# A change to a kernel

A Trainium2 kernel in Tile. Each change is traced through the code before it is run; then its result is given, and at the end why.

## The inputs

From the reference program:

~~~python
D_MODEL = 1024
BATCH = 1
SEQ = 2048
DEPTH = 1
CHUNK = 64
D_PLE = 256
BRANCH_W = 512
D_MIX = 3 * BRANCH_W
RWKV_HEADS = 8
RWKV_HEAD_DIM = BRANCH_W // RWKV_HEADS
DECAY_LORA = 64
ICLR_LORA = 64
RWKV_GN_EPS = 64e-5
S5_GROUP = 16
S5_GROUPS = BRANCH_W // S5_GROUP
S5_STATE = 64
LRU_BLOCKS = 8
LRU_BLOCK_DIM = BRANCH_W // LRU_BLOCKS
CONV_WIDTH = 4
LRU_C = 8.0
NORM_EPS = 1e-6
RWKV_SHIFT_W = 3 * BRANCH_W + DECAY_LORA + ICLR_LORA
SPLITS = [RWKV_SHIFT_W,
          RWKV_SHIFT_W + BRANCH_W,
          RWKV_SHIFT_W + 2 * BRANCH_W,
          RWKV_SHIFT_W + 3 * BRANCH_W,
          RWKV_SHIFT_W + 4 * BRANCH_W]
D_IN = RWKV_SHIFT_W + 5 * BRANCH_W
kernel_name = "hymba_rwkv7_s5_rglru_ple"
_first_inputs = setup_inputs
~~~

The reference program's inputs, by name, type and shape:

~~~text
x: float32 [1, 2048, 1024]
p: float32 [1, 1, 2048, 256]
norm_g: float32 [1, 1024]
w_in: float32 [1, 1024, 4224]
rwkv_mu: float32 [1, 1664]
rwkv_w0: float32 [1, 512]
rwkv_w2: float32 [1, 64, 512]
rwkv_a0: float32 [1, 512]
rwkv_a2: float32 [1, 64, 512]
rwkv_k_k: float32 [1, 512]
rwkv_k_a: float32 [1, 512]
rwkv_r_k: float32 [1, 8, 64]
rwkv_ln_w: float32 [1, 512]
rwkv_ln_b: float32 [1, 512]
s5_a_re: float32 [1, 32, 64]
s5_a_im: float32 [1, 32, 64]
s5_log_dt: float32 [1, 32]
s5_b_re: float32 [1, 32, 64, 16]
s5_b_im: float32 [1, 32, 64, 16]
s5_c_re: float32 [1, 32, 16, 64]
s5_c_im: float32 [1, 32, 16, 64]
s5_d: float32 [1, 512]
s5_glu_w: float32 [1, 512, 512]
s5_glu_b: float32 [1, 512]
lru_conv_w: float32 [1, 4, 512]
lru_conv_b: float32 [1, 512]
lru_wa: float32 [1, 8, 64, 64]
lru_ba: float32 [1, 512]
lru_wx: float32 [1, 8, 64, 64]
lru_bx: float32 [1, 512]
lru_lambda: float32 [1, 512]
w_out: float32 [1, 1536, 1024]
ple_w: float32 [1, 256, 1024]
ple_norm_g: float32 [1, 1024]
ple_gate_w: float32 [1, 1024, 1024]
final_norm_g: float32 [1024]
~~~

## The kernel

This version passes the check below. Parts that the changes do not touch are left out, as marked.

~~~python
import itertools
import math
from contextlib import ExitStack
import concourse.bass as bass
import concourse.tile as tile
from concourse import mybir
from concourse.masks import make_identity
from concourse._compat import with_exitstack
F32 = mybir.dt.float32
F32R = mybir.dt.float32r
I32 = mybir.dt.int32
AF = mybir.ActivationFunctionType
ALU = mybir.AluOpType
PSUM = bass.MemoryType.PSUM
DRAM = bass.MemoryType.DRAM
P = 128
D = 1024
W = 512
HALF = 1024
TB = 512
C = 64
NCH = TB // C
KD = D // P
CT = W // P
T5 = 8
EPS = 1e-6
GN_EPS = 64e-5
DECAY = math.exp(-0.5)
TWO_PI = 2.0 * math.pi
MAGIC = 12582912.0
O_K, O_V, O_LORA = 512, 1024, 1536
O_GRW, O_U, O_GS5, O_X, O_GLRU = 1664, 2176, 2688, 3200, 3712
@with_exitstack
def hymba_layer(ctx: ExitStack, tc: tile.TileContext, x, p, norm_g, w_in,
# ... lines 35 to 39 left out
    V, A, G, T = nc.vector, nc.scalar, nc.gpsimd, nc.tensor
    SEQ = x.shape[1]
    NH = SEQ // HALF
    NBLK = HALF // TB
    NT = SEQ // P
    NC5 = SEQ // T5
    x2, out2, p2d = x[0], out[0], p[0, 0]
    dram = ctx.enter_context(tc.tile_pool(name="dram", bufs=1, space=DRAM))
    const = ctx.enter_context(tc.tile_pool(name="const", bufs=1))
    psum = ctx.enter_context(tc.tile_pool(name="psum", bufs=2, space=PSUM))
    Yd = dram.tile([NT, P, 8, P], F32, name="Yd")
    Ys = dram.tile([NT, P, 4, P], F32, name="Ys")
    Hd = dram.tile([SEQ, D], F32, name="Hd")
    Ud = dram.tile([W, T5, NC5], F32, name="Ud")
    Gd = dram.tile([CT, P, SEQ], F32, name="Gd")
    Zd = dram.tile([W, T5, NC5], F32, name="Zd")
    def pmm(bufs=3):
        return psum.tile([P, 512], F32, tag="mm", name="ps_mm", bufs=bufs)
    def pprep():
        return psum.tile([P, 512], F32, tag="prep", name="ps_prep", bufs=2)
    def plate():
        return psum.tile([P, 512], F32, tag="late", name="ps_late", bufs=1)
    def tt(out, a, b, op):
        V.tensor_tensor(out=out, in0=a, in1=b, op=op)
    def mul(out, a, b):
        tt(out, a, b, ALU.mult)
    def add(out, a, b):
        tt(out, a, b, ALU.add)
    def sub(out, a, b):
        tt(out, a, b, ALU.subtract)
    def ts(out, a, s1, op0, s2=None, op1=None):
        if op1 is None:
            V.tensor_scalar(out=out, in0=a, scalar1=s1, scalar2=None, op0=op0)
        else:
            V.tensor_scalar(out=out, in0=a, scalar1=s1, scalar2=s2, op0=op0, op1=op1)
    def stt(out, a, s, b, op0, op1):
        V.scalar_tensor_tensor(out=out, in0=a, scalar=s, in1=b, op0=op0, op1=op1)
    def act(out, in_, func, scale=1.0, bias=0.0):
        A.activation(out=out, in_=in_, func=func, scale=scale, bias=bias)
    def split(hi, lo, raw, src):
        nc.sync.dma_start(out=raw, in_=src)
        A.copy(out=hi, in_=raw)
        sub(lo, raw, hi.bitcast(F32))
    def rsqrt(pool, v, n, tag):
        y = pool.tile([P, n], F32, tag=tag + "y", name=tag + "y", bufs=2)
        G.tensor_tensor(out=y, in0=v, in1=mhalf.broadcast_to([P, n]), op=ALU.pow)
        return y
    ident = const.tile([P, P], F32, name="ident")
    make_identity(nc, ident)
    mhalf = const.tile([P, 1], F32, name="mhalf")
    G.memset(mhalf, -0.5)
    def select(t, pattern, cm, base, op, fill):
        G.affine_select(out=t, in_=t, pattern=pattern, compare_op=op, fill=fill, base=base, channel_multiplier=cm)
    blk = const.tile([P, P], F32, name="blk")
# ... lines 94 to 96 left out
    sel = const.tile([P, 2], F32, name="sel")
# ... lines 98 to 100 left out
    cmask = const.tile([P, TB], F32, name="cmask")
    G.memset(cmask, 1.0)
    G.memset(cmask.rearrange("p (c t) -> p c t", t=C)[:, :, 0:1], 0.0)
    cen = const.tile([P, 64], F32, name="cen")
    add(cen, ident[:, 0:64], ident[:, 64:128])
    ts(cen, cen, 1.0 / 64, ALU.subtract)
    gm = const.tile([P, P], F32, name="gm")
    G.memset(gm, 1.0)
    for r in range(2):
        for q, op in ((0, ALU.is_gt), (1, ALU.is_ge)):
            select(gm[64 * r:64 * r + 64, 64 * q:64 * q + 64], [[1, 64]], -1, 0, op, 0.0)
    xi0 = const.tile([P, 8, 32], F32, name="xi0")
    V.memset(xi0, 0.0)
    V.tensor_reduce(out=xi0[:, 0, 0:4], in_=ident.rearrange("p (j q) -> p q j", q=4), op=ALU.add, axis=mybir.AxisListType.X)
    for i in range(1, 8):
        V.tensor_copy(out=xi0[:, i, 4 * i:4 * i + 4], in_=xi0[:, 0, 0:4])
    rows = []
    with tc.tile_pool(name="setup", bufs=1) as sp:
        stage = sp.tile([P, P], F32, name="stage")
        V.memset(stage, 0.0)
        off = {}
        def row(name, ap, n):
            off[name] = (sum(r[1] for r in rows), n)
            rows.append((name, n))
            o = off[name][0]
            nc.sync.dma_start(out=stage[o:o + n, :], in_=ap)
# ... lines 127 to 135 left out
        T.transpose(out=pst[:, 0:P], in_=stage, identity=ident)
        pc = const.tile([P, P], F32, name="pc")
        V.tensor_copy(out=pc, in_=pst[:, 0:P])
    def col(name, i, n=1):
        o = off[name][0] + i
        return pc[:, o:o + n]
    dc = const.tile([P, 64], F32, name="dc")
# ... lines 143 to 150 left out
    with tc.tile_pool(name="spl", bufs=1) as sp:
        lam = col("lam", 0, 4)
        e = sp.tile([P, 4], F32, name="e")
        s = sp.tile([P, 4], F32, name="s")
        s2 = sp.tile([P, 4], F32, name="s2")
        pl = sp.tile([P, 4], F32, name="pl")
        act(e, lam, AF.Abs)
        act(e, e, AF.Exp, scale=-1.0)
        ts(s, e, 2.0, ALU.add)
        V.reciprocal(out=s, in_=s)
# ... lines 161 to 167 left out
        ts(e, lam, -1.0, ALU.mult, 0.0, ALU.max)
        stt(pl, pl, 2.0, e, ALU.mult, ALU.add)
        ts(dc[:, o_sp:o_sp + 4], pl, 8.0, ALU.mult)
        ts(dc[:, o_sm:o_sm + 4], pl, -8.0, ALU.mult)
    def dcol(o, i):
        return dc[:, o + i:o + i + 1]
    wla = const.tile([P, W], F32, name="wla")
    nc.sync.dma_start(out=wla[0:64], in_=rwkv_w2[0])
    nc.sync.dma_start(out=wla[64:128], in_=rwkv_a2[0])
    carry = const.tile([P, 13], F32, name="carry")
    V.memset(carry, 0.0)
    lru_tail = const.tile([P, 4, 3], F32, name="lru_tail")
    V.memset(lru_tail, 0.0)
    lru_h = const.tile([P, 4], F32, name="lru_h")
    V.memset(lru_h, 0.0)
    s_carry = const.tile([P, 4, 64], F32, name="s_carry")
    V.memset(s_carry, 0.0)
    rws, xws = ExitStack(), ExitStack()
    rf = rws.enter_context(tc.tile_pool(name="rf", bufs=1, side="right", reuse_waits="tile"))
    rz = rws.enter_context(tc.tile_pool(name="rz", bufs=1, side="right", reuse_waits="tile"))
    rv = rws.enter_context(tc.tile_pool(name="rv", bufs=1, side="right", reuse_waits="tile"))
    rw = rws.enter_context(tc.tile_pool(name="rw", bufs=1, side="right", reuse_waits="tile"))
    rl = rws.enter_context(tc.tile_pool(name="rl", bufs=1, side="right", reuse_waits="tile"))
    LATE = {"kkr", "gr", "tm", "kb", "uv", "p0", "dl", "bon", "g2", "tc", "pt", "sd"}
    def pool_of(tag):
        return rl if tag in LATE else rf if tag == "tf" else rw
    wpool = xws.enter_context(tc.tile_pool(name="wpool", bufs=2, side="left", reuse_waits="tile"))
    xpool = xws.enter_context(tc.tile_pool(name="xpool", bufs=1, side="left", reuse_waits="tile"))
    def ring(tag, bufs):
        return lambda name: pool_of(tag).tile([P, TB], F32, tag=tag, name=name, bufs=bufs)
    tmp_f, tmp_p, tmp_c = ring("tf", 8), ring("tp", 6), ring("tc", 3)
    def load_xn(half):
        xh, xl = {}, {}
        for blk_i in range(NBLK):
            t0 = half * HALF + blk_i * TB
            xt = {}
            ss = rw.tile([P, 8], F32, tag="xss", name="xss", bufs=2)
            for q in range(4):
                for n in range(2):
                    xt[q, n] = tmp_f("xt")
                    nc.sync.dma_start(out=xt[q, n], in_=x2[t0 + q * P:t0 + (q + 1) * P, n * 512:(n + 1) * 512])
                    junk = pmm()
                    A.activation(out=junk, in_=xt[q, n], func=AF.Square, accum_out=ss[:, 4 * n + q:4 * n + q + 1])
            sv = rw.tile([P, 4], F32, tag="xsv", name="xsv", bufs=2)
            add(sv, ss[:, 0:4], ss[:, 4:8])
            ts(sv, sv, 1.0 / D, ALU.mult, EPS, ALU.add)
            rs = rsqrt(rw, sv, 4, "xr")
            for q in range(4):
                for n in range(2):
                    ts(xt[q, n], xt[q, n], rs[:, q:q + 1], ALU.mult)
            for k in range(KD):
                ps = pmm()
                for q in range(4):
                    T.transpose(out=ps[:, q * P:(q + 1) * P], in_=xt[q, k // 4][:, (k % 4) * P:(k % 4 + 1) * P],
                                identity=ident)
                h = xpool.tile([P, TB], F32R, tag=f"xh{k}_{blk_i}", name="xh")
                l = xpool.tile([P, TB], F32R, tag=f"xl{k}_{blk_i}", name="xl")
                act(h, ps, AF.Copy, scale=col("norm_g", k))
                stt(l, ps, col("norm_g", k), h.bitcast(F32), ALU.mult, ALU.subtract)
                xh[k, blk_i], xl[k, blk_i] = h, l
        return xh, xl
    w_v = w_in[0].rearrange("(k p) n -> p k n", p=P)
    def load_w(c0):
        hi = wpool.tile([P, KD, P], F32R, tag="whi", name="whi", bufs=2)
        lo = wpool.tile([P, KD, P], F32R, tag="wlo", name="wlo", bufs=2)
        for j in range(2):
            raw = wpool.tile([P, KD // 2, P], F32, tag="raw", name="wraw", bufs=3)
            ks = slice(j * KD // 2, (j + 1) * KD // 2)
            split(hi[:, ks], lo[:, ks], raw, w_v[:, ks, c0:c0 + P])
        return hi, lo
    def inproj(xn, w, blk_i):
        xh, xl = xn
        hi, lo = w
        ps = pmm()
        for k in range(KD):
            T.matmul(out=ps, lhsT=hi[:, k], rhs=xh[k, blk_i], start=(k == 0), stop=False)
            T.matmul(out=ps, lhsT=lo[:, k], rhs=xh[k, blk_i], start=False, stop=False)
            T.matmul(out=ps, lhsT=hi[:, k], rhs=xl[k, blk_i], start=False, stop=(k == KD - 1))
        return ps
    def shift(dst, ps, i):
        act(dst, ps, AF.Copy, scale=dcol(o_mu1, i))
        stt(dst[:, 0:1], carry[:, i:i + 1], col("mu", i), dst[:, 0:1], ALU.mult, ALU.add)
        stt(dst[:, 1:TB], ps[:, 0:TB - 1], col("mu", i), dst[:, 1:TB], ALU.mult, ALU.add)
        V.tensor_copy(out=carry[:, i:i + 1], in_=ps[:, TB - 1:TB])
    def gate2(g, ps):
        act(g, ps, AF.Tanh, scale=0.5)
        stt(g, g, 1.0, ps, ALU.add, ALU.mult)
        return g
    def spill_y(y, dst, ct, t0):
        nc.sync.dma_start(out=dst[t0 // P:t0 // P + 4, :, ct, :].rearrange("a c t -> c a t"),
                          in_=y.rearrange("c (a t) -> c a t", t=P))
    def lora(xn):
        w = load_w(O_LORA)
        zl = rz.tile([P, HALF], F32, tag="zl", name="zl", bufs=1)
        for b in range(NBLK):
            z = zl[:, b * TB:(b + 1) * TB]
            shift(z, inproj(xn, w, b), 12)
            act(z[0:64], z[0:64], AF.Tanh)
        return zl
    def rwkv_prep(hp, half, b, z, zl):
        k, r, v = z
        t0 = b * TB
        def wt(tag, shape=None, bufs=1):
            if shape is None:
                return tmp_p(tag)
            return pool_of(tag).tile(shape, F32, tag=tag, name=tag, bufs=bufs)
        ch = lambda t: t.rearrange("p (c t) -> p c t", t=C)
        ps, psa = pprep(), pprep()
        T.matmul(out=ps, lhsT=wla[0:64, hp * P:(hp + 1) * P], rhs=zl[0:64, t0:t0 + TB], start=True, stop=True)
        T.matmul(out=psa, lhsT=wla[64:128, hp * P:(hp + 1) * P], rhs=zl[64:128, t0:t0 + TB], start=True, stop=True)
        s = wt("s")
        act(s, ps, AF.Tanh, scale=0.5, bias=dcol(o_w0, hp))
        ts(s, s, 1.0, ALU.add)
        psl = wt("psl")
        V.tensor_tensor_scan(out=psl, data0=cmask, data1=s, initial=0.0, op0=ALU.mult, op1=ALU.add)
        ep = wt("ep", [P, NCH, C + 1])
        einv = wt("einv")
        V.memset(ep[:, :, 0:1], 1.0)
        act(ep[:, :, 1:C + 1], ch(psl), AF.Exp, scale=-0.5 * DECAY)
        act(einv, psl, AF.Exp, scale=0.5 * DECAY)
        dl = wt("dl", [P, NCH], 2)
        V.tensor_copy(out=dl, in_=ep[:, :, C])
        ta = wt("ta")
        act(ta, psa, AF.Tanh, scale=0.5, bias=dcol(o_a0, hp))
        kk = wt("kk")
        act(kk, k, AF.Copy, scale=col("k_k", hp))
        sq = wt("sq")
        act(sq, kk, AF.Square)
        psn = pprep()
        T.matmul(out=psn[0:2], lhsT=sel, rhs=sq, start=True, stop=True)
        nrow = wt("nrow")
        A.copy(out=nrow[0:2], in_=psn[0:2])
        nd = dram.tile([2, 2, NCH, 32], F32, tag="nd", name="nd", bufs=2)
        for bl in range(2):
            nc.sync.dma_start(out=nd[:, bl], in_=nrow[0:2].rearrange("h (c b t) -> h b c t", b=2, t=32)[:, bl])
        inv = wt("inv", [P, 32], 2)
        nc.sync.dma_start(out=inv, in_=nd.rearrange("h b c t -> (h b c) t").unsqueeze(1).broadcast_to([32, 4, 32]))
        ts(inv, inv, 1e-24, ALU.max)
        V.reciprocal(out=inv, in_=inv)
        kkr = wt("kkr", [P, NCH, 2, C], 2)
        mul(kkr[:, :, 0], ch(kk), ep[:, :, 0:C])
        mul(kkr[:, :, 1], ch(r), ep[:, :, 1:C + 1])
        km = wt("km")
        ts(km, ta, dcol(o_ka2, hp), ALU.mult, dcol(o_ka1, hp), ALU.add)
        mul(km, km, k)
        b2 = wt("b2")
        stt(b2, ta, 1.0, kk, ALU.add, ALU.mult)
        bk = wt("bk", [P, NCH, 2, C])
        for h in range(2):
            hs = slice(64 * h, 64 * h + 64)
            stt(bk[hs, :, h], ch(b2)[hs], 0.5, ch(einv)[hs], ALU.mult, ALU.mult)
            mul(bk[hs, :, 1 - h], ch(km)[hs], ch(einv)[hs])
        stt(r, r, col("r_k", hp), km, ALU.mult, ALU.mult)
        psq = pprep()
        T.matmul(out=psq, lhsT=blk, rhs=r, start=True, stop=True)
        bon = wt("bon", [P, TB], 2)
        mul(bon, psq, v)
        gk = wt("gk", [P, NCH, 2, C], 1)
        gr = wt("gr", [P, NCH, 2, C], 2)
        gd = wt("gd", [P, NCH, 32], 1)
        for dst, j in ((gk, 0), (gr, 1)):
            for h in range(2):
                hs = slice(64 * h, 64 * h + 64)
                ps = pprep()
                for c in range(NCH):
                    T.matmul(out=ps[:, c * C:(c + 1) * C], lhsT=bk[hs, c].rearrange("p a t -> p (a t)"),
                             rhs=kkr[hs, c, j], start=True, stop=True)
                for bl in range(2 if j == 0 else 0):
                    g = slice(64 * h + 32 * bl, 64 * h + 32 * bl + 32)
                    A.copy(out=gd[g], in_=ch(ps)[g, :, 32 * bl:32 * bl + 32])
                mul(dst[:, :, h], ch(ps), gm[:, j * C:(j + 1) * C].unsqueeze(1).broadcast_to([P, NCH, C]))
        kb = wt("kb", [P, NCH, P], 1)
        for q in range(2):
            ps = plate()
            for c in range(4):
                T.transpose(out=ps[:, c * P:(c + 1) * P], in_=bk[:, 4 * q + c].rearrange("p a t -> p (a t)"),
                            identity=ident)
            A.copy(out=kb[:, 4 * q:4 * q + 4], in_=ps.rearrange("p (c t) -> p c t", t=P))
        uv = wt("uv", [P, NCH, 2, C], 2)
        psv = plate()
        for c in range(NCH):
            for h in range(2):
                hs, os = slice(64 * h, 64 * h + 64), slice(64 * (1 - h), 64 * (1 - h) + 64)
                T.matmul(out=psv[os, c * C:(c + 1) * C], lhsT=v[hs, c * C:(c + 1) * C], rhs=cen[hs],
                         start=True, stop=True, tile_position=(64 * h, 64 * (1 - h)))
        for h in range(2):
            os = slice(64 * (1 - h), 64 * (1 - h) + 64)
            A.copy(out=uv[os, :, h], in_=ch(psv)[os])
        psp = plate()
        for c in range(NCH):
            for h in range(2):
                o = 64 * (1 - h)
                T.matmul(out=psp[64 * h:64 * h + 64, c * C:(c + 1) * C], lhsT=gk[o:o + 64, c, h],
                         rhs=uv[o:o + 64, c, h], start=True, stop=True, tile_position=(o, 64 * h))
        p0 = wt("p0", [P, NCH, C], 1)
        A.copy(out=p0, in_=ch(psp))
        ms = wt("ms", [P, 32, 32])
        V.transpose(out=ms.rearrange("p s t -> p t s"),
                    in_=gd.rearrange("p c t -> p t c").unsqueeze(3).broadcast_to([P, 32, NCH, 4]))
        xs = wt("xs", [P, 8, 32])
        mul(xs, xi0, inv.unsqueeze(1).broadcast_to([P, 8, 32]))
        for o, n in ((0, 16), (16, 15)):
            mul(ms[:, o:o + n, o + 1:32], ms[:, o:o + n, o + 1:32], inv[:, o + 1:32].unsqueeze(1).broadcast_to([P, n, 31 - o]))
        for st in range(31):
            ni, n = st // 4 + 1, 31 - st
            tmp = wt("stmp", [P, 8, 32], 2)
            mul(tmp[:, 0:ni, 0:n], xs[:, 0:ni, st:st + 1].broadcast_to([P, ni, n]),
                ms[:, st:st + 1, st + 1:32].broadcast_to([P, ni, n]))
            sub(xs[:, 0:ni, st + 1:32], xs[:, 0:ni, st + 1:32], tmp[:, 0:ni, 0:n])
        tn = wt("stmp", [P, 8, 32], 2).rearrange("p i (c q) -> p i c q", q=4)
        V.transpose(out=tn.rearrange("p i c q -> p i (c q)"), in_=xs)
        tm = wt("tm", [P, NCH, C], 1)
        for h in range(2):
            V.memset(tm[64 * h + 32:64 * h + 64, :, 0:32], 0.0)
            for bl in range(2):
                g = slice(64 * h + 32 * bl, 64 * h + 32 * bl + 32)
                V.transpose(out=tm[g, :, 32 * bl:32 * bl + 32], in_=tn[g].rearrange("p i c q -> p c i q"))
        psc = plate()
        for c in range(NCH):
            for h in range(2):
                o = 64 * h
                T.matmul(out=psc[o + 32:o + 64, 32 * c:32 * c + 32], lhsT=gk[o:o + 32, c, h, 32:64],
                         rhs=tn[o:o + 32, :, c], start=True, stop=True, tile_position=(o, o + 32))
        qn = wt("stmp", [P, 8, 32], 2)
        for h in range(2):
            hs = slice(64 * h + 32, 64 * h + 64)
            A.copy(out=qn[hs], in_=psc[hs, 0:256].rearrange("p (c t) -> p c t", t=32))
        psd = plate()
        for c in range(NCH):
            for h in range(2):
                o = 64 * h
                T.matmul(out=psd[o:o + 32, 32 * c:32 * c + 32], lhsT=qn[o + 32:o + 64, c],
                         rhs=tm[o + 32:o + 64, c, 32:64], start=True, stop=True, tile_position=(o + 32, o))
        for h in range(2):
            hs = slice(64 * h, 64 * h + 32)
            act(tm[hs, :, 32:64], psd[hs, 0:256].rearrange("p (c t) -> p c t", t=32), AF.Copy, scale=-1.0)
        return kkr, gr, tm, kb, uv, p0, dl, bon
    def rwkv_chain(hp, half, b, q_, g2):
        kkr, gr, tm, kb, uv, p0, dl, bon = q_
        def wt(tag, shape=None, bufs=1):
            if shape is None:
                return tmp_c(tag)
            return pool_of(tag).tile(shape, F32, tag=tag, name=tag, bufs=bufs)
        sa = tmp_c("sa").rearrange("p (a b) -> p a b", b=C)
        V.tensor_copy(out=sa[:, 0], in_=s_carry[:, hp])
        for c in range(NCH):
            ps = psum.tile([P, 512], F32, tag="chain", name="ps_chain", bufs=1)
            for h in range(2):
                hs = slice(64 * h, 64 * h + 64)
                T.matmul(out=ps[hs, 0:64], lhsT=kkr[hs, c, 0], rhs=sa[hs, c], start=True, stop=True,
                         tile_position=(64 * h, 64 * h))
            pt = wt("pt", [P, C], 2)
            add(pt, ps[:, 0:64], p0[:, c])
            for h in range(2):
                hs = slice(64 * h, 64 * h + 64)
                T.matmul(out=ps[hs, 64:128], lhsT=tm[hs, c], rhs=pt[hs], start=True, stop=True,
                         tile_position=(64 * h, 64 * h))
            for h in range(2):
                hs = slice(64 * h, 64 * h + 64)
                ts(uv[hs, c, h], ps[hs, 64:128], -1.0, ALU.mult)
            sd = wt("sd", [P, C], 2)
            act(sd, sa[:, c], AF.Copy, scale=dl[:, c:c + 1])
            for h in range(2):
                hs = slice(64 * h, 64 * h + 64)
                T.matmul(out=ps[hs, 128:192], lhsT=kb[:, c, 64 * h:64 * h + 64], rhs=uv[:, c, h], start=True, stop=True,
                         tile_position=(0, 64 * h))
            dst = sa[:, c + 1] if c + 1 < NCH else s_carry[:, hp]
            stt(dst, ps[:, 128:192], dl[:, c:c + 1], sd, ALU.mult, ALU.add)
        psy = psum.tile([P, 512], F32, tag="y", name="ps_y", bufs=1)
        for c in range(NCH):
            for h in range(2):
                hs = slice(64 * h, 64 * h + 64)
                T.matmul(out=psy[hs, c * C:(c + 1) * C], lhsT=sa[hs, c], rhs=kkr[hs, c, 1], start=(c == 0), stop=False,
                         tile_position=(64 * h, 64 * h), skip_group_check=True)
        for c in range(NCH):
            for h in range(2):
                hs = slice(64 * h, 64 * h + 64)
                T.matmul(out=psy[hs, c * C:(c + 1) * C], lhsT=uv[:, c, h], rhs=gr[:, c, h], start=False,
                         stop=True, tile_position=(0, 64 * h), skip_group_check=True)
        rst = wt("rst")
        act(rst, psy, AF.Square)
        psr = plate()
        T.matmul(out=psr, lhsT=blk, rhs=rst, start=True, stop=True)
        rst = wt("rst")
        act(rst, psr, AF.Ln, scale=1.0 / 64, bias=gneps)
        act(rst, rst, AF.Exp, scale=-0.5)
        mul(rst, psy, rst)
        stt(rst, rst, col("ln_w", hp), bon, ALU.mult, ALU.add)
        stt(rst, rst, col("ln_b", hp), g2, ALU.add, ALU.mult)
        spill_y(rst, Yd, hp, half * HALF + b * TB)
    gneps = const.tile([P, 1], F32, name="gneps")
    V.memset(gneps, GN_EPS)
    def rwkv_in(hp, xn):
        zs = [[], []]
        for nm, o, i in (("k", O_K, 4 + hp), ("r", 0, hp), ("v", O_V, 8 + hp)):
            w = load_w(o + hp * P)
            for b in range(NBLK):
                z = (rv if nm == "v" else rz).tile([P, TB], F32, tag="z" + nm, name="z" + nm, bufs=ZB[nm])
                shift(z, inproj(xn, w, b), i)
                zs[b].append(z)
        return zs
    def rwkv_gate(hp, xn):
        w = load_w(O_GRW + hp * P)
        return [gate2(rl.tile([P, TB], F32, tag="g2", name="g2", bufs=2), inproj(xn, w, b)) for b in range(NBLK)]
    ZB = {"k": 2, "r": 2, "v": 3}
    def lru(ct, half, xn):
        def wt(tag, shape=None, bufs=1):
            if shape is None:
                return tmp_f(tag)
            return pool_of(tag).tile(shape, F32, tag=tag, name=tag, bufs=bufs)
        w = load_w(O_X + ct * P)
        wg = load_w(O_GLRU + ct * P)
        wab = rz.tile([P, 2, P], F32, tag="wab", name="wab", bufs=1)
        V.memset(wab, 0.0)
        for q, src in ((0, lru_wa), (1, lru_wx)):
            for b in range(2):
                nc.sync.dma_start(out=wab[64 * b:64 * b + 64, q, 64 * b:64 * b + 64], in_=src[0, 2 * ct + b])
        for b in range(NBLK):
            ps = inproj(xn, w, b)
            xc = wt("xc")
            act(xc, ps, AF.Identity, scale=col("conv_w", 12 + ct), bias=col("conv_b", ct))
            for j in range(3):
                n = 3 - j
                cw = col("conv_w", 4 * j + ct)
                stt(xc[:, n:TB], ps[:, 0:TB - n], cw, xc[:, n:TB], ALU.mult, ALU.add)
                stt(xc[:, 0:n], lru_tail[:, ct, j:3], cw, xc[:, 0:n], ALU.mult, ALU.add)
            V.tensor_copy(out=lru_tail[:, ct], in_=ps[:, TB - 3:TB])
            g2 = gate2(tmp_f("g2"), inproj(xn, wg, b))
            psr, psi = pmm(), pmm()
            T.matmul(out=psr, lhsT=wab[:, 0], rhs=xc, start=True, stop=True)
            T.matmul(out=psi, lhsT=wab[:, 1], rhs=xc, start=True, stop=True)
            r_ = wt("lr")
            act(r_, psr, AF.Sigmoid, bias=col("ba", ct))
            ti = wt("li")
            act(ti, psi, AF.Tanh, scale=0.5, bias=dcol(o_bx, ct))
            th = wt("lth")
            act(th, r_, AF.Tanh, scale=dcol(o_sp, ct))
            a = wt("la")
            act(a, r_, AF.Exp, scale=dcol(o_sm, ct))
            act(r_, a, AF.Square)
            stt(th, r_, 1.0, th, ALU.add, ALU.mult)
            act(th, th, AF.Sqrt, scale=0.25)
            stt(ti, ti, 1.0, xc, ALU.add, ALU.mult)
            mul(ti, ti, th)
            h = wt("lh")
            V.tensor_tensor_scan(out=h, data0=a, data1=ti, initial=lru_h[:, ct:ct + 1], op0=ALU.mult, op1=ALU.add)
            V.tensor_copy(out=lru_h[:, ct:ct + 1], in_=h[:, TB - 1:TB])
            mul(h, h, g2)
            spill_y(h, Yd, 4 + ct, half * HALF + b * TB)
    def s5_in(ct, half, xn):
        w = load_w(O_U + ct * P)
        wg = load_w(O_GS5 + ct * P)
        for b in range(NBLK):
            t0 = half * HALF + b * TB
            ps = inproj(xn, w, b)
            us = tmp_f("us").rearrange("p (j c) -> p j c", j=T5)
            A.copy(out=us, in_=ps.rearrange("p (c j) -> p j c", j=T5))
            nc.sync.dma_start(out=Ud[ct * P:(ct + 1) * P, :, t0 // T5:(t0 + TB) // T5], in_=us)
            psg = inproj(xn, wg, b)
            g2 = gate2(tmp_f("g2"), psg)
            nc.sync.dma_start(out=Gd[ct, :, t0:t0 + TB], in_=g2)
    def fill(i, half, xn):
        f, j = ((lru, 0), (lru, 2), (s5_in, 0), (s5_in, 2))[i // 2]
        f(j + i % 2, half, xn)
    for half in range(NH):
        xn = load_xn(half)
        zl = lora(xn)
        zs = rwkv_in(0, xn)
        for hp in range(4):
            pre = rwkv_prep(hp, half, 0, zs[0], zl)
            fill(2 * hp, half, xn)
            g2 = rwkv_gate(hp, xn)
            rwkv_chain(hp, half, 0, pre, g2[0])
            pre = rwkv_prep(hp, half, 1, zs[1], zl)
            if hp < 3:
                zs = rwkv_in(hp + 1, xn)
            fill(2 * hp + 1, half, xn)
            rwkv_chain(hp, half, 1, pre, g2[1])
    xws.close()
    rws.close()
    def split_rows(pool, src, rows_, nm, stage):
        hs_, ls_ = [], []
        for k in rows_:
            l = pool.tile([P, D], F32R, name=f"{nm}l{k}")
            h = pool.tile([P, D], F32R, name=f"{nm}h{k}")
            split(h, l, stage(), src[k * P:(k + 1) * P])
            hs_.append(h)
            ls_.append(l)
        return hs_, ls_
    def mm3(ps, a_h, a_l, b_h, b_l, n):
        nk = len(b_h)
        ns = slice(n * 512, (n + 1) * 512)
        for k in range(nk):
            T.matmul(out=ps, lhsT=a_h[:, k], rhs=b_h[k][:, ns], start=(k == 0), stop=False)
            T.matmul(out=ps, lhsT=a_l[:, k], rhs=b_h[k][:, ns], start=False, stop=False)
            T.matmul(out=ps, lhsT=a_h[:, k], rhs=b_l[k][:, ns], start=False, stop=(k == nk - 1))
    def split_y(pool, src, i, n, scale):
        yr = hq.tile([P, n, P], F32, tag="ht", name="yr", bufs=3)
        nc.sync.dma_start(out=yr, in_=src[i])
        yl = pool.tile([P, n, P], F32R, tag="yl", name="yl", bufs=2)
        yh = pool.tile([P, n, P], F32R, tag="yh", name="yh", bufs=2)
        act(yh, yr, AF.Copy, scale=scale)
        stt(yl, yr, scale, yh.bitcast(F32), ALU.mult, ALU.subtract)
        return yh, yl
    s5c, ow = ExitStack(), ExitStack()
    sc = s5c.enter_context(tc.tile_pool(name="s5c", bufs=1, side="left", reuse_waits="tile"))
    wp = ow.enter_context(tc.tile_pool(name="wp", bufs=1, side="left", reuse_waits="tile"))
    hq = ctx.enter_context(tc.tile_pool(name="hq", bufs=1, side="right", reuse_waits="tile"))
    wq = ctx.enter_context(tc.tile_pool(name="wq", bufs=1, side="right", reuse_waits="tile"))
    gwp = ctx.enter_context(tc.tile_pool(name="gwp", bufs=1, side="right", reuse_waits="tile"))
    def stage_q():
        return hq.tile([P, D], F32, tag="ht", name="st", bufs=3)
    woh, wol = split_rows(wp, w_out[0], (0, 1, 2, 3, 8, 9, 10, 11), "wo", stage_q)
    def o1a(i):
        ht = hq.tile([P, D], F32, tag="ht", name="ht", bufs=3)
        nc.sync.dma_start(out=ht, in_=x2[i * P:(i + 1) * P])
        yh, yl = split_y(wq, Yd, i, 8, 0.5)
        for n in range(2):
            ps = pmm()
            mm3(ps, yh, yl, woh, wol, n)
            add(ht[:, n * 512:(n + 1) * 512], ps, ht[:, n * 512:(n + 1) * 512])
        nc.sync.dma_start(out=Hd[i * P:(i + 1) * P], in_=ht)
    glw = []
    for j in range(2):
        l = gwp.tile([P, 2, W], F32R, tag="g4", name="gll", bufs=4)
        h = gwp.tile([P, 2, W], F32R, tag="g4", name="glh", bufs=4)
# ... lines 594 to 596 left out
    def o1a_next(n):
        for _ in range(n):
            i = next(todo, None)
            if i is not None:
                o1a(i)
    NG = 32
    ar = sc.tile([P, NG], F32, name="ar")
    ai = sc.tile([P, NG], F32, name="ai")
    al = sc.tile([P, NG], F32, name="al")
    thp = sc.tile([P, NG], F32, name="thp")
    rho = sc.tile([P, NG], F32, name="rho")
    fr = sc.tile([P, NG], F32, name="fr")
    wr = sc.tile([P, NG], F32, name="wr")
    wi = sc.tile([P, NG], F32, name="wi")
    pr = sc.tile([P, 9, NG], F32, name="pr")
    pi = sc.tile([P, 9, NG], F32, name="pi")
    prd = sc.tile([P, T5, NG], F32, name="prd")
    pid = sc.tile([P, T5, NG], F32, name="pid")
    tmps = [sc.tile([P, NG], F32, name=f"stm{i}") for i in range(8)]
    t0_, t1_, t2_, t3_, t4_, t5_, t6_, t7_ = tmps
    st32 = sc.tile([NG, 2, P], F32, name="st32")
# ... lines 618 to 620 left out
    ps = pprep()
    T.transpose(out=ps[:, 0:NG], in_=st32[:, 0], identity=ident[0:NG, 0:NG])
    T.transpose(out=ps[:, NG:2 * NG], in_=st32[:, 1], identity=ident[0:NG, 0:NG])
    V.tensor_copy(out=ar, in_=ps[:, 0:NG])
    V.tensor_copy(out=ai, in_=ps[:, NG:2 * NG])
    nc.sync.dma_start(out=t0_, in_=s5_log_dt.broadcast_to([P, NG]))
    act(t0_, t0_, AF.Exp)
    mul(al, ar, t0_)
    mul(thp, ai, t0_)
    act(t1_, al, AF.Tanh, scale=0.5)
    ts(t2_, t1_, -1.0, ALU.mult, 1.0, ALU.add)
    V.reciprocal(out=t2_, in_=t2_)
    stt(t1_, t1_, 2.0, t2_, ALU.mult, ALU.mult)
    ts(t2_, thp, 1.0 / TWO_PI, ALU.mult, MAGIC, ALU.add)
    ts(t2_, t2_, MAGIC, ALU.subtract)
    for cst in (6.28125, 0.0019353071693331003, TWO_PI - 6.28125 - 0.0019353071693331003):
        stt(thp, t2_, -cst, thp, ALU.mult, ALU.add)
    ts(thp, thp, 3.1415925, ALU.min, -3.1415925, ALU.max)
    act(t3_, thp, AF.Sin)
    act(t4_, thp, AF.Sin, scale=0.5)
    mul(t4_, t4_, t4_)
    ts(t5_, t4_, -2.0, ALU.mult, 1.0, ALU.add)
# ... lines 643 to 650 left out
    mul(t7_, t1_, t5_)
    stt(t7_, t4_, -2.0, t7_, ALU.mult, ALU.add)
    mul(t2_, ar, ar)
    mul(t0_, ai, ai)
    add(t2_, t2_, t0_)
    V.reciprocal(out=t2_, in_=t2_)
# ... lines 657 to 675 left out
        V.tensor_copy(out=prd[:, b], in_=pr[:, 7 - b])
        V.tensor_copy(out=pid[:, b], in_=pi[:, 7 - b])
    ip = sc.tile([P, 2 * P + 16], F32, name="ip")
    V.tensor_copy(out=ip[:, 0:P], in_=ident)
    V.tensor_copy(out=ip[:, P:P + 64], in_=ident[:, 64:128])
    ts(ip[:, P + 64:2 * P], ident[:, 0:64], -1.0, ALU.mult)
    dm = sc.tile([P, 16], F32, name="dm")
    V.tensor_copy(out=dm, in_=ident[:, 112:128])
    ramp = sc.tile([P, NC5], F32, name="ramp")
    G.iota(ramp, pattern=[[1, NC5]], base=1, channel_multiplier=0, allow_small_or_imprecise_dtypes=True)
    db = sc.tile([P, W], F32, name="db")
    nc.sync.dma_start(out=db, in_=s5_d.broadcast_to([P, W]))
    bb1 = sc.tile([P, NG, 16], F32, name="bb1")
    bb2 = sc.tile([P, NG, 16], F32, name="bb2")
    q1 = sc.tile([P, CT, P], F32, name="q1")
    q2 = sc.tile([P, CT, P], F32, name="q2")
    s5t = ExitStack()
    st_ = s5t.enter_context(tc.tile_pool(name="s5t", bufs=1, side="right", reuse_waits="tile"))
    b1 = st_.tile([P, NG, 16], F32, name="b1")
    b2 = st_.tile([P, NG, 16], F32, name="b2")
    bre, bim = (a[0].rearrange("g p h -> p g h") for a in (s5_b_re, s5_b_im))
    for dst, a, b in ((b1, bre, bim), (b2, bim, bre)):
# ... lines 698 to 700 left out
    def bc(t):
        return t.unsqueeze(2).broadcast_to([P, NG, 16])
    bt = st_.tile([P, NG, 16], F32, name="bt")
# ... lines 704 to 709 left out
    cst_ = st_.tile([P, CT, 3, 64], F32, name="cst_")
# ... lines 711 to 714 left out
    V.tensor_copy(out=cst_[:, :, 2], in_=cst_[:, :, 0])
    for j, dst in ((0, q1), (1, q2)):
        ps = pprep()
# ... lines 718 to 720 left out
        V.tensor_copy(out=dst, in_=ps.rearrange("p (a b) -> p a b", b=P))
# ... lines 722 to 725 left out
    sw = s5s.enter_context(tc.tile_pool(name="s5w", bufs=1, side="right", reuse_waits="tile"))
    S4 = [P, 8, 16, T5]
    def s5_batch(ct):
        gs = slice(8 * ct, 8 * ct + 8)
        def wt(tag, shape, bufs=1):
            return sw.tile(shape, F32, tag=tag, name=tag, bufs=bufs)
# ... lines 732 to 740 left out
        def pw(a):
            return a[:, :, gs].rearrange("p m g -> p g m").unsqueeze(3).broadcast_to(zt)
# ... lines 743 to 774 left out
        A.copy(out=tb, in_=tj.rearrange("p j g h -> p g h j"))
        for q4 in range(2):
# ... lines 777 to 785 left out
            for g2 in (2 * q4, 2 * q4 + 1):
                zs = wt("zs", [P, 2, NC5], 2)
                psy = psum.tile([P, 2, 256], F32, tag=("late", "chain", "y")[g2 % 3], name="ps_s5y", bufs=1)
# ... lines 789 to 819 left out
    fa = ctx.enter_context(tc.tile_pool(name="fa", bufs=1, side="right", reuse_waits="tile"))
    glu = ExitStack()
    gp = glu.enter_context(tc.tile_pool(name="glu", bufs=1, side="right", reuse_waits="tile"))
    for b in range(SEQ // TB):
        zg, zh, zl = [], [], []
        for ct in range(CT):
            z = gp.tile([P, T5, TB // T5], F32, tag=f"zg{ct}", name="zg", bufs=1)
            nc.sync.dma_start(out=z, in_=Zd[ct * P:(ct + 1) * P, :, b * TB // T5:(b + 1) * TB // T5])
            zv = z.rearrange("p j c -> p c j")
            h = gp.tile([P, TB], F32R, tag=f"zh{ct}", name="zh", bufs=1)
            l = gp.tile([P, TB], F32R, tag=f"zl{ct}", name="zl", bufs=1)
# ... lines 831 to 835 left out
        for ct in range(CT):
# ... lines 837 to 843 left out
            g2 = gp.tile([P, TB], F32, tag="g2", name="g2s", bufs=2)
            nc.sync.dma_start(out=g2, in_=Gd[ct, :, b * TB:(b + 1) * TB])
            tq = gp.tile([P, TB], F32, tag="tq", name="tq", bufs=1)
# ... lines 847 to 852 left out
        if b == 0:
            wsh, wsl = split_rows(fa, w_out[0], range(4, 8), "ws", lambda: fa.tile([P, D], F32, tag="st", name="st", bufs=1))
# ... lines 855 to 857 left out
    fw = ctx.enter_context(tc.tile_pool(name="fw", bufs=1, side="left", reuse_waits="tile"))
    fp = ctx.enter_context(tc.tile_pool(name="fp", bufs=1, side="right", reuse_waits="tile"))
    stages = itertools.cycle([(fa, "st"), (fp, "hr")])
    def stage_f():
        pool, tag = next(stages)
        return pool.tile([P, D], F32, tag=tag, name="st", bufs=1)
    pwh, pwl = split_rows(fw, ple_w[0], range(2), "pw", stage_f)
    gwh, gwl = split_rows(fw, ple_gate_w[0], range(KD), "pg", stage_f)
    png = fp.tile([P, D], F32, name="png")
    nc.sync.dma_start(out=png, in_=ple_norm_g.broadcast_to([P, D]))
    fng = fp.tile([P, D], F32, name="fng")
    nc.sync.dma_start(out=fng, in_=final_norm_g.unsqueeze(0).broadcast_to([P, D]))
    def stage_a(i):
        pt = fa.tile([P, 256], F32, tag="pt", name="pt", bufs=1)
        nc.sync.dma_start(out=pt, in_=p2d[i * P:(i + 1) * P])
        ps = pprep()
        for k in range(2):
            T.transpose(out=ps[:, k * P:(k + 1) * P], in_=pt[:, k * P:(k + 1) * P], identity=ident)
        ph = fa.tile([P, 2, P], F32R, tag="ph", name="ph", bufs=2)
        pl = fa.tile([P, 2, P], F32R, tag="pl", name="pl", bufs=2)
        psx = ps[:, 0:256].rearrange("p (k t) -> p k t", t=P)
        A.copy(out=ph, in_=psx)
        sub(pl, psx, ph.bitcast(F32))
        hr = hq.tile([P, D], F32, tag="ht", name="hr", bufs=3) if i % 3 < 2 else fp.tile([P, D], F32, tag="hr", name="hr", bufs=1)
# ... lines 882 to 888 left out
    def stage_b(i, ph, pl, hr):
        hh = fp.tile([P, KD, P], F32R, tag="hh", name="hh", bufs=2)
        hl = fp.tile([P, KD, P], F32R, tag="hl", name="hl", bufs=2)
# ... lines 892 to 899 left out
        e = gwp.tile([P, D], F32, tag="g4", name="e", bufs=4)
        se = fp.tile([P, 2], F32, tag="se", name="se", bufs=2)
        for n in range(2):
# ... lines 903 to 906 left out
            junk = fp.tile([P, 512], F32, tag="junk", name="fj", bufs=1)
            A.activation(out=junk, in_=e[:, ns], func=AF.Square, accum_out=se[:, n:n + 1])
        s1 = fp.tile([P, 1], F32, tag="s1", name="s1", bufs=2)
# ... lines 910 to 913 left out
        tg = gwp.tile([P, D], F32, tag="g4", name="ftg", bufs=4)
# ... lines 915 to 921 left out
        s2 = fp.tile([P, 1], F32, tag="s2", name="s2", bufs=2)
        A.activation(out=tg, in_=e, func=AF.Square, accum_out=s2)
        ts(s2, s2, 1.0 / D, ALU.mult, EPS, ALU.add)
        rf = rsqrt(fp, s2, 1, "rf")
# ... lines 926 to 932 left out
_INS = ["x", "p", "norm_g", "w_in",
# ... lines 934 to 937 left out
def kernel(**inputs):
# ... lines 939 to 943 left out
    for name in _INS:
        a = np.ascontiguousarray(inputs[name])
        arrays[f"in_{name}"] = a
        args.append(nc.dram_tensor(f"in_{name}", a.shape, mybir.dt.from_np(a.dtype), kind="ExternalInput").ap())
    o = nc.dram_tensor("out_0", inputs["x"].shape, F32, kind="ExternalOutput").ap()
# ... lines 949 to 953 left out
~~~

## The check

Each version is built for the chip and then run in the instruction-level simulator with its race detector on. The run must end, and the outputs must be finite and agree with the reference within bounds. A version can fail by a data race, a semaphore race, a deadlock, NaN or inf, wrong values, a read of memory that it has not written, or a refusal by the build. The simulator fills memory that was never written with NaN and refuses most reads of bytes that still belong to an earlier tile. Tile gives a tile its slot at its first write; tiles of one tag take their slots in the order in which the code first writes them, while other ready work may be reordered; a deadlock over slots is found when the kernel is built.

## Change 1, to the kernel above

~~~diff
--- before.py
+++ after.py
@@ -188,14 +188,14 @@
     rv = rws.enter_context(tc.tile_pool(name="rv", bufs=1, side="right", reuse_waits="tile"))
     rw = rws.enter_context(tc.tile_pool(name="rw", bufs=1, side="right", reuse_waits="tile"))
     rl = rws.enter_context(tc.tile_pool(name="rl", bufs=1, side="right", reuse_waits="tile"))
-    LATE = {"kkr", "gr", "tm", "kb", "uv", "p0", "dl", "bon", "g2", "tc", "pt", "sd"}
+    LATE = {"kx", "gr", "tm", "kb", "uv", "p0", "dl", "bon", "g2", "tc", "pt", "sd"}
     def pool_of(tag):
         return rl if tag in LATE else rf if tag == "tf" else rw
     wpool = xws.enter_context(tc.tile_pool(name="wpool", bufs=2, side="left", reuse_waits="tile"))
     xpool = xws.enter_context(tc.tile_pool(name="xpool", bufs=1, side="left", reuse_waits="tile"))
     def ring(tag, bufs):
         return lambda name: pool_of(tag).tile([P, TB], F32, tag=tag, name=name, bufs=bufs)
-    tmp_f, tmp_p, tmp_c = ring("tf", 8), ring("tp", 6), ring("tc", 3)
+    tmp_f, tmp_p, tmp_c = ring("tf", 7), ring("tp", 6), ring("tc", 2)
     def load_xn(half):
         xh, xl = {}, {}
         for blk_i in range(NBLK):
@@ -204,7 +204,7 @@
             ss = rw.tile([P, 8], F32, tag="xss", name="xss", bufs=2)
             for q in range(4):
                 for n in range(2):
-                    xt[q, n] = tmp_f("xt")
+                    xt[q, n] = (tmp_p if q == 3 else tmp_f)("xt")
                     nc.sync.dma_start(out=xt[q, n], in_=x2[t0 + q * P:t0 + (q + 1) * P, n * 512:(n + 1) * 512])
                     junk = pmm()
                     A.activation(out=junk, in_=xt[q, n], func=AF.Square, accum_out=ss[:, 4 * n + q:4 * n + q + 1])
@@ -304,9 +304,11 @@
         nc.sync.dma_start(out=inv, in_=nd.rearrange("h b c t -> (h b c) t").unsqueeze(1).broadcast_to([32, 4, 32]))
         ts(inv, inv, 1e-24, ALU.max)
         V.reciprocal(out=inv, in_=inv)
-        kkr = wt("kkr", [P, NCH, 2, C], 2)
-        mul(kkr[:, :, 0], ch(kk), ep[:, :, 0:C])
-        mul(kkr[:, :, 1], ch(r), ep[:, :, 1:C + 1])
+        kx = wt("kx", [P, NCH, 3, C], 2)
+        mul(kx[:, :, 2], ch(r), ep[:, :, 1:C + 1])
+        for h in range(2):
+            hs = slice(64 * h, 64 * h + 64)
+            mul(kx[hs, :, h], ch(kk)[hs], ep[hs, :, 0:C])
         km = wt("km")
         ts(km, ta, dcol(o_ka2, hp), ALU.mult, dcol(o_ka1, hp), ALU.add)
         mul(km, km, k)
@@ -322,21 +324,26 @@
         T.matmul(out=psq, lhsT=blk, rhs=r, start=True, stop=True)
         bon = wt("bon", [P, TB], 2)
         mul(bon, psq, v)
-        gk = wt("gk", [P, NCH, 2, C], 1)
         gr = wt("gr", [P, NCH, 2, C], 2)
         gd = wt("gd", [P, NCH, 32], 1)
-        for dst, j in ((gk, 0), (gr, 1)):
+        go = wt("go", [P, NCH, 32], 1)
+        for j in range(2):
             for h in range(2):
-                hs = slice(64 * h, 64 * h + 64)
+                hs, os = slice(64 * h, 64 * h + 64), slice(64 * (1 - h), 64 * (1 - h) + 64)
                 ps = pprep()
                 for c in range(NCH):
                     T.matmul(out=ps[:, c * C:(c + 1) * C], lhsT=bk[hs, c].rearrange("p a t -> p (a t)"),
-                             rhs=kkr[hs, c, j], start=True, stop=True)
-                for bl in range(2 if j == 0 else 0):
-                    g = slice(64 * h + 32 * bl, 64 * h + 32 * bl + 32)
-                    A.copy(out=gd[g], in_=ch(ps)[g, :, 32 * bl:32 * bl + 32])
-                mul(dst[:, :, h], ch(ps), gm[:, j * C:(j + 1) * C].unsqueeze(1).broadcast_to([P, NCH, C]))
-        kb = wt("kb", [P, NCH, P], 1)
+                             rhs=kx[hs, c, 2 if j else h], start=True, stop=True)
+                if j == 0:
+                    for bl in range(2):
+                        g = slice(64 * h + 32 * bl, 64 * h + 32 * bl + 32)
+                        A.copy(out=gd[g], in_=ch(ps)[g, :, 32 * bl:32 * bl + 32])
+                    g = slice(64 * h, 64 * h + 32)
+                    A.copy(out=go[g], in_=ch(ps)[g, :, 32:64])
+                    mul(kx[os, :, h], ch(ps)[os], gm[os, 0:C].unsqueeze(1).broadcast_to([64, NCH, C]))
+                else:
+                    mul(gr[:, :, h], ch(ps), gm[:, C:2 * C].unsqueeze(1).broadcast_to([P, NCH, C]))
+        kb = wt("kb", [P, NCH, P], 2)
         for q in range(2):
             ps = plate()
             for c in range(4):
@@ -353,14 +360,6 @@
         for h in range(2):
             os = slice(64 * (1 - h), 64 * (1 - h) + 64)
             A.copy(out=uv[os, :, h], in_=ch(psv)[os])
-        psp = plate()
-        for c in range(NCH):
-            for h in range(2):
-                o = 64 * (1 - h)
-                T.matmul(out=psp[64 * h:64 * h + 64, c * C:(c + 1) * C], lhsT=gk[o:o + 64, c, h],
-                         rhs=uv[o:o + 64, c, h], start=True, stop=True, tile_position=(o, 64 * h))
-        p0 = wt("p0", [P, NCH, C], 1)
-        A.copy(out=p0, in_=ch(psp))
         ms = wt("ms", [P, 32, 32])
         V.transpose(out=ms.rearrange("p s t -> p t s"),
                     in_=gd.rearrange("p c t -> p t c").unsqueeze(3).broadcast_to([P, 32, NCH, 4]))
@@ -376,7 +375,7 @@
             sub(xs[:, 0:ni, st + 1:32], xs[:, 0:ni, st + 1:32], tmp[:, 0:ni, 0:n])
         tn = wt("stmp", [P, 8, 32], 2).rearrange("p i (c q) -> p i c q", q=4)
         V.transpose(out=tn.rearrange("p i c q -> p i (c q)"), in_=xs)
-        tm = wt("tm", [P, NCH, C], 1)
+        tm = wt("tm", [P, NCH, C], 2)
         for h in range(2):
             V.memset(tm[64 * h + 32:64 * h + 64, :, 0:32], 0.0)
             for bl in range(2):
@@ -386,7 +385,7 @@
         for c in range(NCH):
             for h in range(2):
                 o = 64 * h
-                T.matmul(out=psc[o + 32:o + 64, 32 * c:32 * c + 32], lhsT=gk[o:o + 32, c, h, 32:64],
+                T.matmul(out=psc[o + 32:o + 64, 32 * c:32 * c + 32], lhsT=go[o:o + 32, c],
                          rhs=tn[o:o + 32, :, c], start=True, stop=True, tile_position=(o, o + 32))
         qn = wt("stmp", [P, 8, 32], 2)
         for h in range(2):
@@ -401,49 +400,47 @@
         for h in range(2):
             hs = slice(64 * h, 64 * h + 32)
             act(tm[hs, :, 32:64], psd[hs, 0:256].rearrange("p (c t) -> p c t", t=32), AF.Copy, scale=-1.0)
-        return kkr, gr, tm, kb, uv, p0, dl, bon
+        return kx, gr, tm, kb, uv, dl, bon
     def rwkv_chain(hp, half, b, q_, g2):
-        kkr, gr, tm, kb, uv, p0, dl, bon = q_
+        kx, gr, tm, kb, uv, dl, bon = q_
+        heads = [slice(0, 64), slice(64, 128)]
         def wt(tag, shape=None, bufs=1):
             if shape is None:
                 return tmp_c(tag)
             return pool_of(tag).tile(shape, F32, tag=tag, name=tag, bufs=bufs)
-        sa = tmp_c("sa").rearrange("p (a b) -> p a b", b=C)
-        V.tensor_copy(out=sa[:, 0], in_=s_carry[:, hp])
+        for h, hs in enumerate(heads):
+            V.tensor_copy(out=uv[hs, 0, h], in_=s_carry[hs, hp])
+        psy = psum.tile([P, 512], F32, tag="y", name="ps_y", bufs=1)
         for c in range(NCH):
+            yc = slice(c * C, (c + 1) * C)
             ps = psum.tile([P, 512], F32, tag="chain", name="ps_chain", bufs=1)
-            for h in range(2):
-                hs = slice(64 * h, 64 * h + 64)
-                T.matmul(out=ps[hs, 0:64], lhsT=kkr[hs, c, 0], rhs=sa[hs, c], start=True, stop=True,
-                         tile_position=(64 * h, 64 * h))
+            for h, hs in enumerate(heads):
+                T.matmul(out=ps[hs, 0:64], lhsT=kx[:, c, h], rhs=uv[:, c, h], start=True, stop=True,
+                         tile_position=(0, 64 * h))
+            for h, hs in enumerate(heads):
+                T.matmul(out=psy[hs, yc], lhsT=uv[hs, c, h], rhs=kx[hs, c, 2], start=(c == 0), stop=False,
+                         tile_position=(64 * h, 64 * h), skip_group_check=True)
+            sd = wt("sd", [P, C], 2)
+            for h, hs in enumerate(heads):
+                act(sd[hs], uv[hs, c, h], AF.Copy, scale=dl[hs, c:c + 1])
             pt = wt("pt", [P, C], 2)
-            add(pt, ps[:, 0:64], p0[:, c])
-            for h in range(2):
-                hs = slice(64 * h, 64 * h + 64)
+            V.tensor_copy(out=pt, in_=ps[:, 0:64])
+            for h, hs in enumerate(heads):
                 T.matmul(out=ps[hs, 64:128], lhsT=tm[hs, c], rhs=pt[hs], start=True, stop=True,
                          tile_position=(64 * h, 64 * h))
-            for h in range(2):
-                hs = slice(64 * h, 64 * h + 64)
+            for h, hs in enumerate(heads):
                 ts(uv[hs, c, h], ps[hs, 64:128], -1.0, ALU.mult)
-            sd = wt("sd", [P, C], 2)
-            act(sd, sa[:, c], AF.Copy, scale=dl[:, c:c + 1])
-            for h in range(2):
-                hs = slice(64 * h, 64 * h + 64)
-                T.matmul(out=ps[hs, 128:192], lhsT=kb[:, c, 64 * h:64 * h + 64], rhs=uv[:, c, h], start=True, stop=True,
+            for h, hs in enumerate(heads):
+                T.matmul(out=ps[hs, 128:192], lhsT=kb[:, c, hs], rhs=uv[:, c, h], start=True, stop=True,
                          tile_position=(0, 64 * h))
-            dst = sa[:, c + 1] if c + 1 < NCH else s_carry[:, hp]
-            stt(dst, ps[:, 128:192], dl[:, c:c + 1], sd, ALU.mult, ALU.add)
-        psy = psum.tile([P, 512], F32, tag="y", name="ps_y", bufs=1)
-        for c in range(NCH):
-            for h in range(2):
-                hs = slice(64 * h, 64 * h + 64)
-                T.matmul(out=psy[hs, c * C:(c + 1) * C], lhsT=sa[hs, c], rhs=kkr[hs, c, 1], start=(c == 0), stop=False,
-                         tile_position=(64 * h, 64 * h), skip_group_check=True)
-        for c in range(NCH):
-            for h in range(2):
-                hs = slice(64 * h, 64 * h + 64)
-                T.matmul(out=psy[hs, c * C:(c + 1) * C], lhsT=uv[:, c, h], rhs=gr[:, c, h], start=False,
-                         stop=True, tile_position=(0, 64 * h), skip_group_check=True)
+            if c + 1 < NCH:
+                for h, hs in enumerate(heads):
+                    stt(uv[hs, c + 1, h], ps[hs, 128:192], dl[hs, c:c + 1], sd[hs], ALU.mult, ALU.add)
+            else:
+                stt(s_carry[:, hp], ps[:, 128:192], dl[:, c:c + 1], sd, ALU.mult, ALU.add)
+            for h, hs in enumerate(heads):
+                T.matmul(out=psy[hs, yc], lhsT=uv[:, c, h], rhs=gr[:, c, h], start=False, stop=True,
+                         tile_position=(0, 64 * h), skip_group_check=True)
         rst = wt("rst")
         act(rst, psy, AF.Square)
         psr = plate()
@@ -469,7 +466,7 @@
     def rwkv_gate(hp, xn):
         w = load_w(O_GRW + hp * P)
         return [gate2(rl.tile([P, TB], F32, tag="g2", name="g2", bufs=2), inproj(xn, w, b)) for b in range(NBLK)]
-    ZB = {"k": 2, "r": 2, "v": 3}
+    ZB = {"k": 2, "r": 2, "v": 2}
     def lru(ct, half, xn):
         def wt(tag, shape=None, bufs=1):
             if shape is None:
@@ -509,7 +506,7 @@
             act(th, th, AF.Sqrt, scale=0.25)
             stt(ti, ti, 1.0, xc, ALU.add, ALU.mult)
             mul(ti, ti, th)
-            h = wt("lh")
+            h = r_
             V.tensor_tensor_scan(out=h, data0=a, data1=ti, initial=lru_h[:, ct:ct + 1], op0=ALU.mult, op1=ALU.add)
             V.tensor_copy(out=lru_h[:, ct:ct + 1], in_=h[:, TB - 1:TB])
             mul(h, h, g2)
~~~

### Trace

1. The hunks, in order.
- `LATE`: `"kkr"` becomes `"kx"`, so `kx` goes to pool `rl`. Rings: `tf` 8 to 7, `tc` 3 to 2.
- `load_xn`: `xt` for q == 3 comes from `tp` instead of `tf`.
- `rwkv_prep`, operands: `kkr` [P,8,2,64] becomes `kx` [P,8,3,64]; plane 2 is r·ep, and plane h holds kk·ep on head h's rows only.
- `rwkv_prep`, Gram part: `gk` is gone; `go` [P,8,32] is new in `rw`; the masked Gram goes into `kx[os, :, h]`; `kb` and `tm` go to 2 bufs.
- `psp` and `p0` are removed; `psc` takes `go` as lhsT.
- `rwkv_chain`: the state lives in `uv[hs, c, h]` instead of `sa`; `psy` is accumulated inside the c loop.
- `ZB["v"]` 3 to 2.
- `lru`: `h = r_` replaces a ring tile.

2. Space, per partition. `kx` is 8·3·64·4 = 6144 bytes, two of them 12288, against 8192 for `kkr`: +4096. `kb` +4096, `tm` +2048, `p0` −2048, `tc` −2048, so `rl` grows by 6144. `rw` loses `gk` (4096) and gains `go` (1024): −3072. `rf` −2048, `rv` −2048. The net is −1024 on the right side, so the total shrinks and the passing version bounds it.

3. Is seven enough for `tf` in `load_xn`? Per block, q = 0, 1, 2 take six `tf` tiles and q = 3 takes two `tp`. All eight must be live together until the transposes, and 6 ≤ 7, 2 ≤ 6. Block 1's first `xt` takes the seventh slot and the second waits for block 0's transposes, which need nothing from block 1. In half 1 the two `tp` tiles queue behind the last `rwkv_prep` of half 0, whose work does not depend on `load_xn(1)`. No cycle appears.

4. The `lru` ring. Per b the tiles are xc, g2, lr, li, lth, la: six. For b = 1, xc takes the seventh slot; g2 takes the slot of an earlier tile once b = 0 has finished with it, and b = 0 needs no tile of b = 1. Does `h = r_` destroy a live value? `r_` last holds a², read by `stt(th, r_, 1.0, th, ALU.add, ALU.mult)`. The scan into `h` then reads `a`, `ti` and `lru_h[:, ct:ct + 1]`, and `ti` was formed by `mul(ti, ti, th)`, after that stt. No input of the scan is `r_`. The overwrite is of a dead value.

5. `v` with two buffers. Readers of a `v` tile are `mul(bon, psq, v)` and the `psv` matmuls, all in `rwkv_prep`. `rwkv_in(hp + 1, xn)` stands after `rwkv_prep(hp, half, 1, ...)`, so both tiles have had their last reader before the third is written. `k` and `r` already live with two in the same order.

6. Contents of `kx`. `mul(kx[:, :, 2], ch(r), ep[:, :, 1:C + 1])` precedes `stt(r, r, ...)`, so it gets the unmodified r. For j = 0, h = 0 the matmul reads rows 0–63 of plane 0, then `mul(kx[os, :, h], ...)` writes rows 64–127 of plane 0. For h = 1 it reads rows 64–127 of plane 1 and writes rows 0–63 of plane 1. Each write misses the rows read by either matmul. With plane 2 whole, all three planes are written on all 128 rows.

7. Is the masked block the one that was in `gk`? The old code read `gk[o:o + 64, c, h]` with o = 64·(1−h), which is `os`, and the mask `gm[os, 0:C]` is the same strict one. Operands: one PSUM input, one SBUF input at partition start 64 or 0, fp32 SBUF output; VectorE may do that.

8. `go` replaces `gk[o:o+32, c, h, 32:64]` but is unmasked. On those entries the row index is 0–31 and the column 32–63, and `ALU.is_gt` keeps column − row > 0, which is true throughout. The values agree. `go` is written on rows 64h to 64h+31, and `psc` reads `go[o:o + 32, c]` with o = 64h; the unwritten rows 32–63 and 96–127 have no reader.

9. The chain's algebra. `ps[hs, 0:64]` = kx[:, c, h]ᵀ·uv[:, c, h]. Rows hs give (kk·ep)ᵀ·S, rows os give gkᵀ·v, which is the old first matmul plus `p0`. For this, `uv[os]` comes from `psv` in prep, and `uv[hs, 0, h]` from the copy of `s_carry`, `uv[hs, c+1, h]` from the stt. At c = 0, 3 and 7 every row is written before the read; at c = 7 the stt goes to `s_carry` instead of index 8.

10. Is the state overwritten by u too early? Readers of the state are the `ps` matmul, the first `psy` matmul and the `sd` activations, all written before `ts(uv[hs, c, h], ps[hs, 64:128], -1.0, ALU.mult)`. Tile tracks write-after-read across PE, ACT and DVE, so the ts waits for them. The later `kb` and `gr` matmuls read u on hs and v on os, as before. `sd` is scaled by `dl[hs, c:c + 1]` from the old state, also as before.

11. `psy` bits. At c = 0, h = 0, start clears the bank on quadrants 0 and 1; h = 1 clears quadrants 2 and 3. The Trainium skill's PSUM page says a matmul without the first flag overwrites where the bit is clear and adds where set. So c = 1's state matmul overwrites columns 64–127 and its `gr` matmul adds; c = 7 likewise at 448–511. Could c = 1 run before c = 0's clear? It needs `uv[hs, 1, h]`, written by the stt after the `kb` matmul after the ts, and the ts waits for c = 0's `psy` read. The clear therefore comes first on any schedule.

12. Row tiles: the state matmul uses position (64h, 64h) and the `gr` matmul (0, 64h), into the same bank and quadrants. Tensor matmuls complete in program order by the Trainium skill's TensorE page. Its hazard is named for row tiles of one tiling mode: in each quadrant of `psy` the 64-row matmul has only one row tile, since h selects disjoint quadrants, and the 128-row form has only row 0. The two forms are also kept apart within each c by the ts between them; from c's `gr` to c+1's state matmul stand the stt and its wait on `kb`, not on `gr`, so that order rests on queue order alone, which suffices here.

13. Bank use by DVE: `stt(uv[hs, c + 1, h], ps[hs, 128:192], ...)` for head 0 may meet head 1's `kb` matmul in the same bank. These are disjoint quadrants, and Tile serializes this same-bank pair, two engines on one tile, anyway. Its SBUF operands `sd[hs]` and `dl[hs]` start in one quadrant.

14. Slots in the chain: `tc` holds only the two `rst` tiles; the first dies at the `psr` matmul. `psy` now opens early, but its predecessor ends with `mul(rst, psy, rst)` of the previous chain, which waits for nothing here. `pt` and `sd` keep two each. Removed names `kkr`, `gk`, `p0`, `sa` have no remaining reader in the printed prep and chain; `"p0"` in `LATE` is inert.

15. Forecast. No step left a fault. The riskiest access is the state sharing `uv[hs, c, h]` with u; it is closed by the three readers standing before `ts(uv[hs, c, h], ...)`, and the interleaved `psy` clear is closed by the same chain. Lines left out of `kernel`, `s5_batch`, `stage_a` and `stage_b` are untouched by the diff. The version should pass.

Verdict before the run: it passes the check (chance of passing: 88 in 100).

### Result

The version passed the check.

## Why change 1 passed

A near version deadlocked:

~~~text
DeadlockException: Deadlock detected!
Tile ep_1451 (needed by I-1453, InstMemset from kernel.py::285) is waiting for a slot of tag 'ep' (without tag= or offset=, a tile's tag is its name) of pool 'rw' (bufs=1); all of that tag's slots are held by ep_739.
Tile wab_1953 (needed by I-1954, InstMemset from kernel.py::478) is waiting for a slot of tag 'wab' (without tag= or offset=, a tile's tag is its name) of pool 'rz' (bufs=1); all of that tag's slots are held by wab_1031.
[cut]
~~~

From that version to this one:

~~~diff
--- before.py
+++ after.py
@@ -205,5 +205,5 @@
             for q in range(4):
                 for n in range(2):
-                    xt[q, n] = tmp_f("xt")
+                    xt[q, n] = (tmp_p if q == 3 else tmp_f)("xt")
                     nc.sync.dma_start(out=xt[q, n], in_=x2[t0 + q * P:t0 + (q + 1) * P, n * 512:(n + 1) * 512])
                     junk = pmm()
~~~

The tightest place is `load_xn`. Per block it makes eight `xt` tiles, and all must be live together: the scaling `ts(xt[q, n], xt[q, n], rs[:, q:q + 1], ALU.mult)` needs `rs`, which needs the `ss` columns from all eight squares, and the transposes that release the tiles come after it. The change cuts `ring("tf", 8)` to 7.

`(tmp_p if q == 3 else tmp_f)("xt")` keeps this possible: six tiles in seven `tf` slots, two in six `tp` slots.

The near version differs in that line alone. With `tmp_f("xt")`, the eighth tile waits for a slot that is freed only after `rs`, which waits for the eighth tile's square. That closes a cycle in the first block on every order. The printed part of the message does not name `tf`; it names `ep_1451` and `wab_1953`, likely bystanders. `V.memset(ep[:, :, 0:1], 1.0)` and `V.memset(wab, 0.0)` need no input, so `ep_739` and `wab_1031` could take their only slots, while later readers starve behind `load_xn`.

The passing kernel had eight `tf` slots for exactly eight tiles. The rule comes from the code's counts and the checker's slot rule: a tag needs as many slots as tiles that must be live together.

The trace in hindsight. Step 3 decided it: it counted eight live tiles against 6 of 7 and 2 of 6, which is what the near version's one line undoes. Step 15 named the `uv` sharing as the riskiest access, though the slot count of step 3 was the tighter place. The pass settles, for the checker, the space sum of step 2 and the slots of steps 4, 5 and 14. It does not settle for the chip step 12's "queue order alone, which suffices here": the Trainium skill's PSUM page reports the collision for different row tiles of one tiling mode, and the mix of 64-row and 128-row forms in `psy` is not run on a chip. No step rested on left-out lines.

To carry over. When a change shrinks a tile ring shared by several routines, count for each user the tiles that must be live before the first release; in `load_xn` a statistic over all eight tiles makes that eight, so moving two to another ring is what allows seven.
